# A change to a kernel

A Trainium2 kernel in Tile. Each change is traced through the code before it is run; then its result is given, and at the end why.

## The inputs

From the reference program:

~~~python
D_MODEL = 1024
BATCH = 1
SEQ = 1024
DEPTH = 1
LRU_WIDTH = D_MODEL
LRU_HEADS = 16
LRU_BLOCK = LRU_WIDTH // LRU_HEADS
CONV_WIDTH = 4
CONV_LEFT = 2
RGLRU_C = 8.0
N_DIR = 2
N_HEADS = 16
N_KV_HEADS = 4
HEAD_DIM = 64
GROUP = N_HEADS // N_KV_HEADS
WINDOW = 128
BLOCK = 128
D_FF = ((8 * D_MODEL // 3 + 255) // 256) * 256
N_BRANCH = 2
Q_W = N_HEADS * HEAD_DIM
KV_W = N_KV_HEADS * HEAD_DIM
IN_W = 2 * LRU_WIDTH + Q_W + 2 * KV_W + N_BRANCH * D_MODEL
EPS = 1e-6
NEG_INF = -1e30
kernel_name = "hybrid_rglru_swa_gated_encoder"
_drawn_inputs = setup_inputs
def setup_inputs(seed: int = 0) -> dict:
    key = jax.random.key(seed)
    ks = jax.random.split(key, 20)
    f32 = jnp.float32
    x = jax.random.normal(ks[0], (BATCH, SEQ, D_MODEL), f32)
    norm_mix_g = 1.0 + 0.05 * jax.random.normal(ks[1], (DEPTH, D_MODEL), f32)
    w_in = jax.random.normal(ks[2], (DEPTH, D_MODEL, IN_W), f32) * D_MODEL ** -0.5
    b_gate = 0.01 * jax.random.normal(ks[3], (DEPTH, N_BRANCH * D_MODEL), f32)
    conv_w = jax.random.normal(ks[4], (DEPTH, CONV_WIDTH, LRU_WIDTH), f32) * CONV_WIDTH ** -0.5
    conv_b = 0.01 * jax.random.normal(ks[5], (DEPTH, LRU_WIDTH), f32)
    u = jax.random.uniform(ks[6], (DEPTH, N_DIR, LRU_WIDTH), f32, minval=0.9, maxval=0.999)
    p = u ** (1.0 / RGLRU_C)
    lru_lambda = jnp.log(p) - jnp.log1p(-p)
    lru_wa = jax.random.normal(ks[7], (DEPTH, N_DIR, LRU_HEADS, LRU_BLOCK, LRU_BLOCK), f32) * LRU_BLOCK ** -0.5
    lru_ba = 0.01 * jax.random.normal(ks[8], (DEPTH, N_DIR, LRU_WIDTH), f32)
    lru_wx = jax.random.normal(ks[9], (DEPTH, N_DIR, LRU_HEADS, LRU_BLOCK, LRU_BLOCK), f32) * LRU_BLOCK ** -0.5
    lru_bx = 0.01 * jax.random.normal(ks[10], (DEPTH, N_DIR, LRU_WIDTH), f32)
    attn_sink = 0.5 * jax.random.normal(ks[11], (DEPTH, N_HEADS), f32)
    w_out = jax.random.normal(ks[12], (DEPTH, D_MODEL, D_MODEL), f32) * D_MODEL ** -0.5
    norm_ffn_g = 1.0 + 0.05 * jax.random.normal(ks[13], (DEPTH, D_MODEL), f32)
    w_ffn_in = jax.random.normal(ks[14], (DEPTH, D_MODEL, 2 * D_FF), f32) * D_MODEL ** -0.5
    w_ffn_out = jax.random.normal(ks[15], (DEPTH, D_FF, D_MODEL), f32) * D_FF ** -0.5
    norm_final_g = 1.0 + 0.05 * jax.random.normal(ks[16], (D_MODEL,), f32)
    return {"x": x, "norm_mix_g": norm_mix_g, "w_in": w_in, "b_gate": b_gate,
            "conv_w": conv_w, "conv_b": conv_b, "lru_lambda": lru_lambda,
            "lru_wa": lru_wa, "lru_ba": lru_ba, "lru_wx": lru_wx, "lru_bx": lru_bx,
            "attn_sink": attn_sink, "w_out": w_out, "norm_ffn_g": norm_ffn_g,
            "w_ffn_in": w_ffn_in, "w_ffn_out": w_ffn_out, "norm_final_g": norm_final_g}
def setup_inputs(seed=0):
    import zlib
    import numpy as np
    out = dict(_drawn_inputs(seed))
    spreads = {}
    factors = {'b_gate': 40.222, 'lru_ba': 64.0, 'lru_bx': 50.899, 'attn_sink': 5.651}
    for name, (base, spread) in spreads.items():
        noise = np.random.default_rng([zlib.crc32(name.encode()), seed]).standard_normal(out[name].shape)
        drawn = base * np.exp(spread * noise) if base else spread * noise
        out[name] = __import__('jax').numpy.asarray(drawn.astype(out[name].dtype))
    for name, factor in factors.items():
        out[name] = (out[name] * factor).astype(out[name].dtype)
    return out
~~~

## The kernel

This version passes the check below. Parts that the changes do not touch are left out, as marked.

~~~python
from contextlib import ExitStack
from heapq import heappop, heappush
from itertools import count
import concourse.bass as bass
import concourse.tile as tile
from concourse import mybir
from concourse._compat import with_exitstack
from concourse.masks import make_identity
F32 = mybir.dt.float32
F32R = mybir.dt.float32r
AF = mybir.ActivationFunctionType
ALU = mybir.AluOpType
PSUM = bass.MemoryType.PSUM
P = 128
S = 1024
D = 1024
KD = D // P
NT = S // P
H = 16
HKV = 4
HD = 64
DFF = 2816
NFF = DFF // P
EPS = 1e-6
C_RG = 8.0
@with_exitstack
def kernel_body(
    ctx: ExitStack,
    tc: tile.TileContext,
    x: bass.AP,
# ... lines 31 to 43 left out
    w_ffn_in: bass.AP,
    w_ffn_out: bass.AP,
    norm_final_g: bass.AP,
    out: bass.AP,
):
    nc = tc.nc
    act, dve, pool, pe = nc.scalar, nc.vector, nc.gpsimd, nc.tensor
    dma = nc.sync.dma_start
    ctx.enter_context(tc.manual_schedule(engines={mybir.EngineType.PE}))
    const = ctx.enter_context(tc.tile_pool(name="const", bufs=1))
    xp = ctx.enter_context(tc.tile_pool(name="xp", bufs=2 * KD))
    kmp = ctx.enter_context(tc.tile_pool(name="kmp", bufs=10))
    wp = ctx.enter_context(tc.tile_pool(name="wp", bufs=3))
    qup = ctx.enter_context(tc.tile_pool(name="qup", bufs=4))
    psA = ctx.enter_context(tc.tile_pool(name="psA", bufs=2, space=PSUM))
    def xtile(name, dt=F32R):
        return xp.tile([P, S], dt, name=name, tag="x")
    def kmtile(name, dt):
        return kmp.tile([P, S], dt, name=name, tag="km")
    def qutile(name, dt=F32):
        return qup.tile([P, S], dt, name=name, tag="qu")
    def ptile():
        return psA.tile([P, 512], F32, name="pa", tag="pa")
    clock = [0.0]
    waiting = []
    serial = count()
    def mm(o, lhsT, rhs, start, stop):
        pe.matmul(o, lhsT, rhs, start=start, stop=stop, skip_group_check=True)
        clock[0] += rhs.shape[-1] * 0.00042
    def tr(o, i):
        pe.transpose(o, i, ident)
        clock[0] += 0.11
    def spawn(gen, delay=0.0):
        heappush(waiting, (clock[0] + delay, next(serial), gen))
    def resume():
        at, _, gen = heappop(waiting)
        clock[0] = max(clock[0], at)
        try:
            spawn(gen, next(gen))
        except StopIteration:
            pass
    def run_due():
        while waiting and waiting[0][0] <= clock[0]:
            resume()
    def drain(flag):
        while not flag():
            resume()
    splits = {}
    prep = {"hi": "pool", "lo": "pool"}
    def to_hi(eng, o, i):
        if eng == "act":
            act.activation(o, i, AF.Copy)
        elif eng == "dve":
            dve.tensor_copy(o, i)
        else:
            pool.tensor_scalar(out=o, in0=i, scalar1=1.0, scalar2=1.0, op0=ALU.mult, op1=ALU.mult)
    def to_lo(eng, o, i, hi):
        (dve if eng == "dve" else pool).tensor_tensor(out=o, in0=i, in1=hi.bitcast(F32), op=ALU.subtract)
    def split_weight(key, src, view, hi_tile, lo_tile):
        raw = wp.tile([P, S], F32, name="wraw", tag="wraw", bufs=2)
        dma(raw.rearrange("p (k n) -> p k n", k=KD) if view == "col" else raw, src)
        to_hi(prep["hi"], hi_tile, raw)
        to_lo(prep["lo"], lo_tile, raw, hi_tile)
        splits[key] = (hi_tile, lo_tile)
    def ring(key, src, view):
        hi = wp.tile([P, S], F32R, name="whi", tag="whi")
        lo = wp.tile([P, S], F32R, name="wlo", tag="wlo")
        split_weight(key, src, view, hi, lo)
    def cols(w, o):
        return w[0, :, o:o + P].rearrange("(k p) n -> p k n", p=P)
# ... lines 114 to 119 left out
    for c in range(KD):
        if c + 1 < KD:
            stream.append((("q", c + 1), cols(w_in, 2048 + (c + 1) * P), "col"))
        stream.append((("zb", c), cols(w_in, 4608 + c * P), "col"))
    order = [("g", 0), ("za", 0), ("u", 0), ("g", 1), ("u", 1), ("za", 1)]
    for c in range(2, KD):
        order += [("u", c), ("g", c), ("za", c)]
    base = {"u": 0, "g": 1024, "za": 3584}
    for w, c in order:
        stream.append(((w, c), cols(w_in, base[w] + c * P), "col"))
    for h in range(2):
        for c in range(KD):
            stream.append((("wo", h, c), w_out[0, c * P:(c + 1) * P, :], "row"))
    stream_index = {k: i for i, (k, _, _) in enumerate(stream)}
    pos = [0]
    def fetch_weights(upto):
        while pos[0] < len(stream) and pos[0] <= upto:
            ring(*stream[pos[0]])
            pos[0] += 1
    def weight(key, ahead=2):
        fetch_weights(stream_index[key] + ahead)
        return splits[key]
    def half_product(key, n, xh, xl, o):
        hi, lo = weight(key)
        hi = hi.rearrange("p (k n) -> p k n", k=KD)
        lo = lo.rearrange("p (k n) -> p k n", k=KD)
        sl = slice(n * 512, (n + 1) * 512)
        for k in range(KD):
            mm(o, hi[:, k, :], xh[k][:, sl], k == 0, False)
            mm(o, hi[:, k, :], xl[k][:, sl], False, False)
            mm(o, lo[:, k, :], xh[k][:, sl], False, k == KD - 1)
            yield
    def project(key, xh, xl, evac):
        for n in range(2):
            ps = ptile()
            yield from half_product(key, n, xh, xl, ps)
            evac(n, slice(n * 512, (n + 1) * 512), ps)
    ident = const.tile([P, P], F32, name="ident")
    make_identity(nc, ident)
    eps_t = const.tile([P, 1], F32, name="eps_t")
    pool.memset(eps_t, EPS)
    pv = const.tile([P, P], F32, name="pv")
    NPAR = 120
    sink = const.tile([P, H], F32, name="sink")
    nsink = const.tile([P, H], F32, name="nsink")
    sp4 = const.tile([P, 16], F32, name="sp4")
    spm8 = const.tile([P, 16], F32, name="spm8")
    hbg = const.tile([P, KD], F32, name="hbg")
    lt = [const.tile([P, 16], F32, name=f"lt{i}") for i in range(4)]
    def g_mix(k):
        return pv[:, k:k + 1]
    def g_ffn(k):
        return pv[:, 8 + k:9 + k]
    def bg(c):
        return pv[:, 16 + c:17 + c]
    def cw(k, c):
        return pv[:, 32 + k * 8 + c:33 + k * 8 + c]
    def cb(c):
        return pv[:, 64 + c:65 + c]
    def gb(t, d, c):
        o = (88, 104)[t] + d * 8 + c
        return pv[:, o:o + 1]
    stat = const.tile([P, 4 * NT], F32, name="stat")
    rstd = const.tile([P, 3 * NT], F32, name="rstd")
    last_sqrt = [None]
    def rms_scale(src, junk, i):
        a = stat[:, i:i + 1]
        r = rstd[:, i:i + 1]
        act.activation(junk, src, AF.Square, accum_out=a)
        last_sqrt[0] = act.activation(r, a, AF.Sqrt, bias=eps_t, scale=1.0 / D).ins
        dve.reciprocal(r, r)
        return r
    def transpose_split(tiles, col, g, ps, xh, xl):
        for j, t in enumerate(tiles):
            tr(ps[:, j * P:(j + 1) * P], t[:, col * P:(col + 1) * P])
        act.activation(xh, ps, AF.Copy, scale=g)
        dve.scalar_tensor_tensor(out=xl, in0=ps, scalar=g, in1=xh.bitcast(F32),
                                 op0=ALU.mult, op1=ALU.subtract)
    def woven(prods, transposes):
        lead = 3
        for k in range(lead):
            transposes(k)
        for k, _ in enumerate(prods):
            if k + lead < KD:
                transposes(k + lead)
            yield
# ... lines 206 to 210 left out
        def f(n, sl, ps):
            for a in range(2):
                kv = 2 * j + a
                if n == 0:
                    Kh[kv] = kmtile(f"kh{kv}", F32R)
                    Kl[kv] = kmtile(f"kl{kv}", F32R)
                src = ps[a * HD:(a + 1) * HD, :]
                for b in range(2):
                    rows = slice(b * HD, (b + 1) * HD)
                    act.activation(Kh[kv][rows, sl], src, AF.Copy)
                    dve.tensor_tensor(out=Kl[kv][rows, sl], in0=src, in1=Kh[kv][rows, sl].bitcast(F32),
                                      op=ALU.subtract)
        return f
    def startup():
        with tc.tile_pool(name="p0", bufs=1) as p0, tc.tile_pool(name="ps0", bufs=1, space=PSUM) as ps0:
            act.activation(stat[:, 4 * NT - 1:4 * NT], eps_t, AF.Sqrt)
            prow = p0.tile([P, P], F32, name="prow", tag="prow")
# ... lines 228 to 238 left out
            for t in range(NT):
                a = p0.tile([P, D], F32, name="xt", tag="xt", bufs=NT)
# ... lines 241 to 247 left out
            pps = ps0.tile([P, 512], F32, name="pps", tag="pps")
            pe.transpose(pps[:, 0:NPAR], prow[0:NPAR, :], ident[0:NPAR, 0:NPAR])
            dve.tensor_copy(pv[:, 0:NPAR], pps[:, 0:NPAR])
            def norm(hf):
                for t in range(4 * hf, 4 * hf + 4):
                    junk = p0.tile([P, D], F32, name="junk", tag="junk", bufs=2)
                    r = rms_scale(xt[t], junk, t)
                    dve.tensor_scalar(out=xt[t], in0=xt[t], scalar1=r, scalar2=None, op0=ALU.mult)
            def transposes(hf):
                sl = slice(hf * 512, hf * 512 + 512)
                def f(k):
                    ps = ps0.tile([P, 512], F32, name="trp", tag="trp", bufs=4)
                    transpose_split(xt[4 * hf:4 * hf + 4], k, g_mix(k), ps, xh[k][:, sl], xl[k][:, sl])
                return f
# ... lines 262 to 271 left out
        e, z, z2, po = lt
        act.activation(e, lam, AF.Abs)
        act.activation(e, e, AF.Exp, scale=-1.0)
# ... lines 275 to 287 left out
    HEAD_TIME = 18.0
    Q = {}
    sB = {}
    att = {"done": 0, "scored": 0, "gated": 0}
    def attention_setup(st):
        p1 = st.enter_context(tc.tile_pool(name="p1", bufs=1))
        psB = st.enter_context(tc.tile_pool(name="ps1", bufs=1, space=PSUM))
        absd = p1.tile([P, 384], F32, name="absd")
        V = p1.tile([P, NT, HKV, 2 * HD], F32R, name="V")
# ... lines 297 to 308 left out
    def attention(p1, psB, absd, V):
        def small(tag):
            return p1.tile([P, 4], F32, name=tag, tag=tag, bufs=4)
        def half(tag, bufs, dt=F32):
            return p1.tile([P, 512], dt, name=tag, tag=tag, bufs=bufs)
        def bank(tag):
            return psB.tile([P, 512], F32, name=tag, tag=tag, bufs=2)
        def evac_v(j):
            def turn(n, vf):
                yield 2.0
                pt = bank("pt")
                for i in range(4):
                    tr(pt[:, i * P:(i + 1) * P], vf[:, i * P:(i + 1) * P])
                pv4 = pt.rearrange("p (b k d) -> p b k d", b=4, k=2)
                vh = V[:, n * 4:n * 4 + 4, 2 * j:2 * j + 2, 0:HD]
                vl = V[:, n * 4:n * 4 + 4, 2 * j:2 * j + 2, HD:2 * HD]
                for kk in range(2):
                    act.activation(vh[:, :, kk, :], pv4[:, :, kk, :], AF.Copy)
                    dve.tensor_tensor(out=vl[:, :, kk, :], in0=pv4[:, :, kk, :],
                                      in1=vh[:, :, kk, :].bitcast(F32), op=ALU.subtract)
            def f(n, sl, ps):
                vf = half("tmp", 2)
                act.activation(vf, ps, AF.Copy)
                spawn(turn(n, vf))
            return f
        def evac_q(c):
            def f(n, sl, ps):
                for a in range(2):
                    if n == 0:
                        drain(lambda: att["scored"] >= 2 * (c - 1))
                        Q[c, a] = qutile("q", F32R)
                    q = Q[c, a]
                    src = ps[a * HD:(a + 1) * HD, :]
                    act.activation(q[0:HD, sl], src, AF.Copy, scale=HD ** -0.5)
                    dve.scalar_tensor_tensor(out=q[HD:P, sl], in0=src, scalar=HD ** -0.5,
                                             in1=q[0:HD, sl].bitcast(F32), op0=ALU.mult, op1=ALU.subtract)
                if n == 1:
                    if c == 0:
                        spawn(heads(), 3.0)
                    Q[c] = clock[0] + 3.0
            return f
        def evac_zb(c):
            def f(n, sl, ps):
                drain(lambda: att["gated"] >= 2 * c + n - 2)
                s = half("sB", 3)
                act.activation(s, ps, AF.Tanh, bias=hbg[:, c:c + 1], scale=0.5)
                sB[c, n] = s
            return f
        def heads():
            start = clock[0]
            for h in range(H):
# ... lines 360 to 362 left out
                bias = p1.tile([P, 384], F32, name="bias", tag="bias", bufs=2)
# ... lines 364 to 369 left out
        def scores(h, bias, prob):
# ... lines 371 to 373 left out
            for hf in range(2):
                mx, nm, sm, es = small("mx"), small("nm"), small("sm"), small("es")
                part = []
                for j in range(4):
# ... lines 378 to 384 left out
                    s = p1.tile([P, 384], F32, name="s", tag="s", bufs=10)
# ... lines 386 to 405 left out
        def values(h, prob):
# ... lines 407 to 411 left out
            def product(kb, ph, pl, q0, n):
                if kb in (3, 4):
                    parts = ((0, 256, 0, 256), (1, 0, 256, 256))
                else:
                    parts = ((q0 // 4, (q0 % 4) * P, 0, n),)
                for i, m in enumerate((ph, pl)):
                    for b, dst, so, w in parts:
                        first = i == 0 and (kb == 0 or (kb == 3 and b == 1))
                        if first:
                            yp[b] = bank("yp")
                        mm(yp[b][:, dst:dst + w], V[:, kb, kv, :], m[:, so:so + w], first,
                           i == 1 and ((kb == 4 and b == 0) or kb == 7))
                if kb in (4, 7):
                    finish(0 if kb == 4 else 1)
            def finish(b):
                if a == 0 and b == 0:
                    mB.append(kmtile(f"y{c}", F32))
                y = mB[c][:, b * 512:(b + 1) * 512]
                tmp = half("tmp", 2)
                act.activation(tmp[rows, :], yp[b][other, :], AF.Copy)
                dve.tensor_tensor(out=y[rows, :], in0=yp[b][rows, :], in1=tmp[rows, :], op=ALU.add)
                if a == 1:
                    att[c, b] = True
                    spawn(gate(c, b))
# ... lines 436 to 463 left out
        def gate(c, b):
            while (c, b) not in sB:
                yield 0.5
            y = mB[c][:, b * 512:(b + 1) * 512]
            dve.scalar_tensor_tensor(out=y, in0=sB.pop((c, b)), scalar=1.0, in1=y, op0=ALU.add, op1=ALU.mult)
            att["gated"] += 1
# ... lines 470 to 472 left out
    def evac_u(c):
        ps = gs.pop(("u", c))
        uc = qutile("uc")
        act.activation(uc, ps, AF.Identity, bias=cb(c), scale=cw(2, c))
        for k in (0, 1, 3):
            sh = k - 2
            lo, hi = max(0, -sh), min(S, S - sh)
            dve.scalar_tensor_tensor(out=uc[:, lo:hi], in0=ps[:, lo + sh:hi + sh], scalar=cw(k, c),
                                     in1=uc[:, lo:hi], op0=ALU.mult, op1=ALU.add)
        gs["uc", c] = uc
    def evac_g(c):
        def f(n, sl, ps):
            if n == 0:
                gs["g", c] = qutile("gg")
            act.activation(gs["g", c][:, sl], ps, AF.Gelu_apprx_tanh)
        return f
    def evac_za(c):
        def f(n, sl, ps):
            if n == 0:
                gs["za", c] = qutile("sA")
            act.activation(gs["za", c][:, sl], ps, AF.Sigmoid, bias=bg(c))
            if n == 1:
                g = gs["g", c]
                pool.tensor_tensor(out=g, in0=g, in1=gs.pop(("za", c)), op=ALU.mult)
                gs["ga", c] = g
        return f
    def lru_chunk(p2, psB, graw, c):
        def t2(tag, bufs=1, dt=F32):
            return p2.tile([P, S], dt, name=tag, tag=tag, bufs=bufs)
# ... lines 502 to 505 left out
        gh = p2.tile([P, 4, P], F32R, name="gh", tag="gh", bufs=2)
        gl = p2.tile([P, 4, P], F32R, name="gl", tag="gl", bufs=2)
# ... lines 508 to 515 left out
        for d in range(2):
            for t in range(2):
                gp = psB.tile([P, S], F32, name="gp", tag="gp", bufs=2)
# ... lines 519 to 542 left out
        for d in range(2):
# ... lines 544 to 551 left out
            hs.append(r)
        dve.tensor_tensor(out=hs[0], in0=hs[0], in1=hs[1], op=ALU.add)
        while ("ga", c) not in gs:
            yield 0.5
        g = gs.pop(("ga", c))
        dve.tensor_tensor(out=g, in0=g, in1=hs[0], op=ALU.mult)
        dve.scalar_tensor_tensor(out=mB[c], in0=mB[c], scalar=0.5, in1=g, op0=ALU.mult, op1=ALU.add)
        lru["done"] += 1
    st1 = ExitStack()
    st2 = ExitStack()
    st2ps = ExitStack()
    def mixers():
        yield from startup()
# ... lines 565 to 570 left out
        for c in range(KD):
            if c + 1 < KD:
                yield from project(("q", c + 1), xh, xl, evac_q(c + 1))
            yield from project(("zb", c), xh, xl, evac_zb(c))
        env = [None]
        def switch():
            if env[0] is None and att["done"] == H and att["gated"] == 2 * KD:
                st1.close()
                p2 = st2.enter_context(tc.tile_pool(name="p2", bufs=1))
                psB = st2ps.enter_context(tc.tile_pool(name="ps2", bufs=1, space=PSUM))
                graw = p2.tile([P, 4, P], F32, name="graw")
                pool.memset(graw, 0.0)
                env[0] = (p2, psB, graw)
        def u_halves(c):
            ps = env[0][1].tile([P, S], F32, name="pu", tag="pu", bufs=1)
            for n in range(2):
                yield from half_product(("u", c), n, xh, xl, ps[:, n * 512:(n + 1) * 512])
            gs["u", c] = ps
            evac_u(c)
            spawn(lru_chunk(*env[0], c))
        for _ in project(("g", 0), xh, xl, evac_g(0)):
            switch()
            yield
        for _ in project(("za", 0), xh, xl, evac_za(0)):
            switch()
            yield
        drain(lambda: att["done"] == H and att["gated"] == 2 * KD)
        switch()
        yield from u_halves(0)
# ... lines 600 to 606 left out
    for _ in mixers():
        run_due()
    prep["hi"], prep["lo"] = "act", "pool"
    drain(lambda: lru["gates"] == KD)
    st2ps.close()
    psB3 = ctx.enter_context(tc.tile_pool(name="ps3", bufs=6, space=PSUM))
    parts = {}
    def bank6():
        return psB3.tile([P, 512], F32, name="wo", tag="wo")
    def merged_split(hf, c):
        m = xtile("mm")
        src = mB[c][:, hf * 512:(hf + 1) * 512]
        act.activation(m[:, 0:512], src, AF.Copy)
        dve.tensor_tensor(out=m[:, 512:1024], in0=src, in1=m[:, 0:512].bitcast(F32), op=ALU.subtract)
        parts[hf, c] = m
    def out_half(hf):
        po = {}
        for c in range(KD):
            if c + 2 < KD and (hf, c + 2) not in parts:
                merged_split(hf, c + 2)
            whi, wlo = weight(("wo", hf, c))
            m = parts.pop((hf, c))
            for j in range(4):
                mh, ml = m[:, j * P:(j + 1) * P], m[:, 512 + j * P:512 + (j + 1) * P]
                for n in range(2):
                    if c == 0:
                        po[j, n] = ptile() if j == 3 else bank6()
                    o = slice(n * 512, (n + 1) * 512)
                    mm(po[j, n], mh, whi[:, o], c == 0, False)
                    mm(po[j, n], ml, whi[:, o], False, False)
                    mm(po[j, n], mh, wlo[:, o], False, c == KD - 1)
                    yield
        return po
    def run(gen):
        while True:
            try:
                next(gen)
            except StopIteration as e:
                return e.value
            run_due()
    x1 = []
    xr = {}
    env2 = {}
    def load_residual(hf):
        for t in range(hf * 4, hf * 4 + 4):
            xr[t] = env2["p3"].tile([P, D], F32, name="xr", tag="xr")
            dma(xr[t], x[0, t * P:(t + 1) * P, :])
    def residual(hf, po):
        for j in range(4):
            t = hf * 4 + j
            for n in range(2):
                o = slice(n * 512, (n + 1) * 512)
                dve.tensor_tensor(out=x1[t][:, o], in0=xr[t][:, o], in1=po[j, n], op=ALU.add)
    def open_residual():
        st2.close()
        p23 = ctx.enter_context(tc.tile_pool(name="p23", bufs=1))
        x1.extend(p23.tile([P, D], F32, name=f"x1_{t}") for t in range(NT))
        env2["s0"] = lambda: p23.tile([P, 512], F32, name="s0", tag="s0")
        env2["stack"] = ExitStack()
        env2["p3"] = env2["stack"].enter_context(tc.tile_pool(name="p3", bufs=4))
        env2["g"] = env2["p3"].tile([P, D], F32, name="gffn", tag="gffn", bufs=1)
        dma(env2["g"], norm_ffn_g[0:1, :].to_broadcast([P, D]))
        load_residual(0)
    def first_half():
        gen = out_half(0)
        while True:
            try:
                next(gen)
            except StopIteration as e:
                return e.value
            if lru["done"] == KD and not x1:
                open_residual()
            yield
    weight(("wo", 0, 0))
    for c in range(4):
        merged_split(0, c)
    lru["mm"] = True
    po = run(first_half())
    def norm2(hf):
        for j in range(4):
            t = hf * 4 + j
            a = qutile("xg") if hf == 0 else xr[t]
            r = rms_scale(x1[t], a, NT + t)
            dve.scalar_tensor_tensor(out=a, in0=x1[t], scalar=r, in1=env2["g"], op0=ALU.mult, op1=ALU.mult)
            xg.append(a)
    xg = []
    residual(0, po)
    for c in range(2):
        merged_split(1, c)
    load_residual(1)
    norm2(0)
    po = run(out_half(1))
    with tc.high_priority():
        residual(1, po)
    lo4, hi4 = slice(0, 512), slice(512, 1024)
    X = {}
    t1 = [None, None]
    def t1_part(j):
        return t1[j // 2][:, (j % 2) * 512:(j % 2) * 512 + 512]
    def operand_x(name, new):
        src = {
            "B11": lambda j: xg[j][:, lo4], "B21": lambda j: xg[j][:, hi4],
            "T3": lambda j: xg[4 + j][:, lo4], "B22": lambda j: xg[4 + j][:, hi4],
            "T1": t1_part, "T2": lambda j: xg[j][:, lo4], "T4": lambda j: xg[j][:, hi4],
        }[name]
        X[name] = []
        for k in range(4):
            ps = bank6()
            for j in range(4):
                tr(ps[:, j * P:(j + 1) * P], src(j)[:, k * P:(k + 1) * P])
            t = new(k)
            with tc.high_priority():
                act.activation(t[:, lo4], ps, AF.Copy)
                dve.tensor_tensor(out=t[:, hi4], in0=ps, in1=t[:, lo4].bitcast(F32), op=ALU.subtract)
            X[name].append(t)
            yield
    WITH = {"A11": "B11", "A12": "B21", "S4": "B22", "A22": "T4", "S1": "T1", "S2": "T2", "S3": "T3"}
    raws = {}
    sums = {}
    opnd = {}
    env4 = {}
    NPRE = 4
    seq = [(c, o) for c in range(NPRE) for o in ("A11", "A12")]
    seq += [(c, o) for c in range(NPRE) for o in ("S1", "S2", "S3", "A22", "S4")]
    seq += [(c, o) for c in range(NPRE, NFF) for o in ("A11", "S1", "S2", "A12", "S3", "A22", "S4")]
    seq_index = {k: i for i, k in enumerate(seq)}
    made = [0]
    def load_pair(c, part):
        if c >= NFF or (c, part) in raws:
            return
        if part == 0:
            t = wp.tile([P, S], F32, name="wraw", tag="wraw", bufs=2)
        elif c == 0:
            t = wp.tile([P, S], F32, name="wup0", tag="wlo")
        else:
            t = qutile("wup")
        dma(t.rearrange("p (k n) -> p k n", k=KD), cols(w_ffn_in, part * DFF + c * P))
        raws[c, part] = t
    def make_operand(c, o):
        if c < NPRE and o in ("A11", "A12"):
            load_pair(c, 0)
            g = raws[c, 0]
            if o == "A12":
                del raws[c, 0]
        else:
            for part in range(2):
                load_pair(c, part)
                if o not in ("A11", "S1", "S2"):
                    load_pair(c + 1, part)
            g = raws[c, 0]
        if o in ("A11", "A12"):
            src = g[:, lo4] if o == "A11" else g[:, hi4]
        else:
            u = raws[c, 1]
            if o == "A22":
                src = u[:, hi4]
            elif o == "S1":
                src = sums[c] = env2["s0"]() if c == 0 else env4["half"]("s", 2)
                pool.tensor_tensor(out=src, in0=u[:, lo4], in1=u[:, hi4], op=ALU.add)
            elif o == "S2":
                src = sums[c]
                pool.tensor_tensor(out=src, in0=src, in1=g[:, lo4], op=ALU.subtract)
            elif o == "S3":
                src = u[:, lo4]
                pool.tensor_tensor(out=src, in0=g[:, lo4], in1=src, op=ALU.subtract)
            else:
                src = sums[c]
                pool.tensor_tensor(out=src, in0=g[:, hi4], in1=src, op=ALU.subtract)
        t = wp.tile([P, S], F32R, name="wop", tag=("whi", "wlo")[made[0] % 2])
        act.activation(t[:, lo4], src, AF.Copy)
        to_lo("pool" if c < 1 else "dve", t[:, hi4], src, t[:, lo4])
        opnd[c, o] = t
    def need_operand(c, o, ahead):
        while made[0] < len(seq) and made[0] <= seq_index[c, o] + ahead:
            make_operand(*seq[made[0]])
            made[0] += 1
    def product(c, o, bank, first, last, ahead=4):
        need_operand(c, o, ahead)
        w = opnd.pop((c, o))
        for k in range(4):
            wh, wl = w[:, k * P:(k + 1) * P], w[:, 512 + k * P:512 + (k + 1) * P]
            xk = X[WITH[o]][k]
            mm(bank, wh, xk[:, lo4], first and k == 0, False)
            mm(bank, wh, xk[:, hi4], False, False)
            mm(bank, wl, xk[:, lo4], False, last and k == 3)
            yield
    dram = ctx.enter_context(tc.tile_pool(name="hid", bufs=1, space=bass.MemoryType.DRAM))
    hid = {}
    def block(c, pre=None):
        a, p1 = pre if pre else (None, None)
        if not pre:
            H = qutile("H")
            a = ptile()
            p1 = H[:, lo4]
            yield from product(c, "A11", a, True, True)
            with tc.high_priority():
                act.activation(p1, a, AF.Copy)
        d = bank6()
        yield from product(c, "S1", d, True, True, 1 if c == 0 else 4)
        b = bank6()
        yield from product(c, "S2", b, True, True)
        u2 = env4["half"]("u2")
        with tc.high_priority():
            dve.tensor_tensor(out=u2, in0=b, in1=p1, op=ALU.add)
        if not pre:
            yield from product(c, "A12", a, False, True)
        else:
            H = qutile("H")
        sg0 = env4["half"]("sg0")
        act.activation(sg0, a, AF.Silu)
        yield from product(c, "S3", b, False, True)
        u3 = env4["half"]("u3")
        with tc.high_priority():
            dve.tensor_tensor(out=u3, in0=b, in1=p1, op=ALU.add)
            dve.tensor_tensor(out=H[:, hi4], in0=u3, in1=d, op=ALU.add)
        if c == NFF - 1:
            fetch_out(1)
        e = bank6()
        yield from product(c, "A22", e, True, True)
        dve.tensor_tensor(out=H[:, lo4], in0=u3, in1=e, op=ALU.subtract)
        (dve if c < NPRE else pool).tensor_tensor(out=H[:, lo4], in0=H[:, lo4], in1=sg0, op=ALU.mult)
        yield from product(c, "S4", d, False, True)
        sg1 = env4["half"]("sg1")
        dve.tensor_tensor(out=sg1, in0=u2, in1=d, op=ALU.add)
        act.activation(sg1, sg1, AF.Silu)
        (dve if c < NPRE else pool).tensor_tensor(out=H[:, hi4], in0=H[:, hi4], in1=sg1, op=ALU.mult)
        hid[c] = dram.tile([P, S], F32, name=f"hid{c}")
        dma(hid[c], H)
    def weave(gen, parts):
        for _ in gen:
            next(parts, None)
            yield
    def swiglu():
        pre = []
        first = operand_x("B11", lambda k: xtile("x2"))
        for _ in range(3):
            next(first)
        p1p = [wp.tile([P, S], F32, name="p1p", tag="whi") for _ in range(NPRE // 2)]
        need_operand(1, "A12", 0)
        norm2(1)
        for j in range(4):
            if j % 2 == 0:
                t1[j // 2] = kmtile("t1", F32)
            pool.tensor_tensor(out=t1_part(j), in0=xg[4 + j][:, lo4], in1=xg[j][:, lo4], op=ALU.subtract)
        def fed():
            yield from first
            yield from operand_x("B21", lambda k: xtile("x2"))
            for j in range(4):
                new, old = xg[4 + j], xg[j]
                dve.tensor_tensor(out=old[:, lo4], in0=new[:, hi4], in1=t1_part(j), op=ALU.subtract)
                pool.tensor_tensor(out=new[:, lo4], in0=new[:, hi4], in1=new[:, lo4], op=ALU.subtract)
                dve.tensor_tensor(out=old[:, hi4], in0=old[:, lo4], in1=old[:, hi4], op=ALU.subtract)
        def later():
            yield from operand_x("T1", lambda k: xtile("x2"))
            yield from operand_x("T2", lambda k: kmtile("x2", F32R))
            yield from operand_x("T3", lambda k: kmtile("x2", F32R))
            yield from operand_x("B22", lambda k: xtile("x2"))
            env2["stack"].close()
            p4 = env4["stack"].enter_context(tc.tile_pool(name="p4", bufs=1))
            env4["half"] = lambda tag, bufs=1: p4.tile([P, 512], F32, name=tag, tag=tag, bufs=bufs)
            env4["x2"] = lambda: p4.tile([P, S], F32R, name="x2", tag="x2", bufs=2)
        parts = fed()
        for c in range(NPRE):
            a = ptile() if c < 2 else bank6()
            p1 = p1p[c // 2][:, (c % 2) * 512:(c % 2) * 512 + 512]
            yield from weave(product(c, "A11", a, True, True, 2), parts)
            with tc.high_priority():
                act.activation(p1, a, AF.Copy)
            yield from weave(product(c, "A12", a, False, True, 2 if c < NPRE - 1 else 0), parts)
            pre.append((a, p1))
            if c == 0:
                for _ in parts:
                    pass
            if c == 1:
                parts = later()
            if c == NPRE - 2:
                load_pair(0, 1)
        need_operand(0, "S2", 0)
        for _ in parts:
            pass
        parts = operand_x("T4", lambda k: kmtile("x2", F32R) if k < 2 else env4["x2"]())
        yield from weave(block(0, pre[0]), parts)
        for c in range(1, NFF):
            yield from block(c, pre[c] if c < NPRE else None)
    NSTREAM = 9
    TAIL = 4
    passes = [(0, c) for c in range(NFF)]
    passes += [(1, c) for c in list(range(NSTREAM)) + list(range(NSTREAM, NFF))]
    fo_w = {}
    fo_h = {}
    ready = [0]
    def fetch_out(i):
        while ready[0] < len(passes) and ready[0] <= i:
            hf, c = passes[ready[0]]
            ready[0] += 1
            raw = env4["half"]("s", 2)
            dma(raw, hid[c][:, hf * 512:(hf + 1) * 512])
            if c < NSTREAM or hf == 0:
                if c < NSTREAM:
                    hi = wp.tile([P, S], F32R, name="whi", tag="whi")
                    lo = wp.tile([P, S], F32R, name="wlo", tag="wlo")
                else:
                    n = c - NSTREAM
                    new = (lambda: xtile("wk")) if n < 8 else (lambda: kmtile("wk", F32R))
                    hi, lo = new(), new()
                split_weight(("fo", c), w_ffn_out[0, c * P:(c + 1) * P, :], "row", hi, lo)
                fo_w[c] = splits.pop(("fo", c))
            t = qutile("h", F32R)
            act.activation(t[:, lo4], raw, AF.Copy)
            dve.tensor_tensor(out=t[:, hi4], in0=raw, in1=t[:, lo4].bitcast(F32), op=ALU.subtract)
            fo_h[hf, c] = t
    env4["stack"] = ExitStack()
    ctx.enter_context(env4["stack"])
    prep["hi"], prep["lo"] = "act", "dve"
    run(swiglu())
    gfin = env4["x2"]().bitcast(F32)
    dma(gfin, norm_final_g.rearrange("(o d) -> o d", o=1).to_broadcast([P, D]))
    def fo_step(po, hf, c, j, first, last):
        whi, wlo = fo_w[c]
        h = fo_h[hf, c]
        hh, hl = h[:, j * P:(j + 1) * P], h[:, 512 + j * P:512 + (j + 1) * P]
        for n in range(2):
            o = slice(n * 512, (n + 1) * 512)
            mm(po[n], hh, whi[:, o], first, False)
            mm(po[n], hl, whi[:, o], False, False)
            mm(po[n], hh, wlo[:, o], False, last)
    def fo_evac(po, t):
        a = [stat[:, 2 * NT + t:2 * NT + t + 1], stat[:, 3 * NT + t:3 * NT + t + 1]]
        for n in range(2):
            o = slice(n * 512, (n + 1) * 512)
            with tc.high_priority():
                dve.tensor_tensor(out=x1[t][:, o], in0=x1[t][:, o], in1=po[n], op=ALU.add)
            junk = env4["half"](("sg0", "sg1")[n])
            act.activation(junk, x1[t][:, o], AF.Square, accum_out=a[n])
        r = rstd[:, 2 * NT + t:2 * NT + t + 1]
        dve.tensor_tensor(out=r, in0=a[0], in1=a[1], op=ALU.add)
        act.activation(r, r, AF.Sqrt, bias=eps_t, scale=1.0 / D)
        dve.reciprocal(r, r)
        for n in range(2):
            o = slice(n * 512, (n + 1) * 512)
            dve.scalar_tensor_tensor(out=x1[t][:, o], in0=x1[t][:, o], scalar=r, in1=gfin[:, o],
                                     op0=ALU.mult, op1=ALU.mult)
            dma(out[0, t * P:(t + 1) * P, o], x1[t][:, o])
    i = 0
    for hf in range(2):
        order = [c for h, c in passes if h == hf]
        body = order if hf == 0 else order[:-TAIL]
        po = {}
        for c in body:
            fetch_out(i + 2)
            i += 1
            for j in range(4):
                if c == body[0]:
                    po[j] = [ptile() if j == 0 else bank6() for _ in range(2)]
                fo_step(po[j], hf, c, j, c == body[0], hf == 0 and c == body[-1])
        if hf == 1:
            fetch_out(len(passes))
            for j in range(4):
                for c in order[-TAIL:]:
                    fo_step(po[j], hf, c, j, False, c == order[-1])
                fo_evac(po[j], 4 + j)
        else:
            for j in range(4):
                fo_evac(po[j], j)
_INS = ['x', 'norm_mix_g', 'w_in', 'b_gate', 'conv_w', 'conv_b', 'lru_lambda', 'lru_wa', 'lru_ba', 'lru_wx',
        'lru_bx', 'attn_sink', 'w_out', 'norm_ffn_g', 'w_ffn_in', 'w_ffn_out', 'norm_final_g']
_OUTS = [((1, 1024, 1024), 'float32')]
def kernel(**inputs):
    import numpy as _np
    import concourse.bacc as _bacc
    import concourse.tile as _tile
    from concourse import mybir as _mybir
    from concourse.bass_utils import run_bass_kernel_spmd as _run
    nc = _bacc.Bacc("TRN2", target_bir_lowering=False, num_devices=1)
    arrays, args = {}, []
    for name in _INS:
        a = _np.ascontiguousarray(inputs[name])
        arrays[f"in_{name}_dram"] = a
        args.append(nc.dram_tensor(f"in_{name}_dram", a.shape, _mybir.dt.from_np(a.dtype), kind="ExternalInput").ap())
    for i, (shape, dtype) in enumerate(_OUTS):
        dt = _mybir.dt.from_np(_np.dtype(dtype))
        args.append(nc.dram_tensor(f"out_{i}_dram", shape, dt, kind="ExternalOutput").ap())
    with _tile.TileContext(nc) as tc:
        kernel_body(tc, *args)
    r = _run(nc, [arrays], core_ids=[0])
    return r.results[0]["out_0_dram"]
~~~

## The check

Each version is built for the chip and then run in the instruction-level simulator with its race detector on. The run must end, and the outputs must be finite and agree with the reference within bounds. A version can fail by a data race, a semaphore race, a deadlock, NaN or inf, wrong values, a read of memory that it has not written, or a refusal by the build. The simulator fills memory that was never written with NaN and refuses most reads of bytes that still belong to an earlier tile. Tile gives a tile its slot at its first write; tiles of one tag take their slots in the order in which the code first writes them, while other ready work may be reordered; a deadlock over slots is found when the kernel is built. The race detector takes semaphore waits and drains, with what follows from them, as order. Queue order serves between TensorE's matmuls and transposes, except in the row-tile case below; on another engine it does not order a compute instruction's write after an earlier compute instruction's read, whatever the distance. It also counts as data races, when nothing orders them, two engines on one PSUM bank and 32-partition quadrant, reads included; two matmuls from different row tiles of one tiling mode into one bank and quadrant; and two Pool instructions in which different Q7 cores both read or both write the same 16 partitions, the cores being counted from each operand's start partition. A wait on an engine's compute instruction covers its earlier compute instructions. Most reads of SBUF or PSUM bytes last written under another tensor's name are refused, padding included.

## Change 1, to the kernel above

~~~diff
--- before.py
+++ after.py
@@ -1,6 +1,6 @@
-from contextlib import ExitStack
+from contextlib import ExitStack, nullcontext
 from heapq import heappop, heappush
-from itertools import count
+from itertools import chain, count
 import concourse.bass as bass
 import concourse.tile as tile
 from concourse import mybir
@@ -725,6 +725,7 @@
     sums = {}
     opnd = {}
     env4 = {}
+    last_sum = [None]
     NPRE = 4
     seq = [(c, o) for c in range(NPRE) for o in ("A11", "A12")]
     seq += [(c, o) for c in range(NPRE) for o in ("S1", "S2", "S3", "A22", "S4")]
@@ -771,14 +772,15 @@
                 pool.tensor_tensor(out=src, in0=g[:, lo4], in1=src, op=ALU.subtract)
             else:
                 src = sums[c]
-                pool.tensor_tensor(out=src, in0=g[:, hi4], in1=src, op=ALU.subtract)
-        t = wp.tile([P, S], F32R, name="wop", tag=("whi", "wlo")[made[0] % 2])
+                last_sum[0] = pool.tensor_tensor(out=src, in0=g[:, hi4], in1=src, op=ALU.subtract).ins
+        t = wp.tile([P, S], F32R, name="wop", tag=("whi", "wlo", "whi", "wlo", "wlo")[made[0] % 5])
         act.activation(t[:, lo4], src, AF.Copy)
         to_lo("pool" if c < 1 else "dve", t[:, hi4], src, t[:, lo4])
         opnd[c, o] = t
     def need_operand(c, o, ahead):
         while made[0] < len(seq) and made[0] <= seq_index[c, o] + ahead:
-            make_operand(*seq[made[0]])
+            with tc.high_priority():
+                make_operand(*seq[made[0]])
             made[0] += 1
     def product(c, o, bank, first, last, ahead=4):
         need_operand(c, o, ahead)
@@ -820,16 +822,22 @@
             dve.tensor_tensor(out=u3, in0=b, in1=p1, op=ALU.add)
             dve.tensor_tensor(out=H[:, hi4], in0=u3, in1=d, op=ALU.add)
         if c == NFF - 1:
-            fetch_out(1)
+            make_step(1)
         e = bank6()
         yield from product(c, "A22", e, True, True)
+        if c >= NPRE:
+            with tc.issue_after(last_sum[0]):
+                next(t2_parts)
         dve.tensor_tensor(out=H[:, lo4], in0=u3, in1=e, op=ALU.subtract)
         (dve if c < NPRE else pool).tensor_tensor(out=H[:, lo4], in0=H[:, lo4], in1=sg0, op=ALU.mult)
         yield from product(c, "S4", d, False, True)
         sg1 = env4["half"]("sg1")
         dve.tensor_tensor(out=sg1, in0=u2, in1=d, op=ALU.add)
         act.activation(sg1, sg1, AF.Silu)
-        (dve if c < NPRE else pool).tensor_tensor(out=H[:, hi4], in0=H[:, hi4], in1=sg1, op=ALU.mult)
+        i = (dve if c < NPRE else pool).tensor_tensor(out=H[:, hi4], in0=H[:, hi4], in1=sg1, op=ALU.mult)
+        if c >= NPRE:
+            with tc.issue_after(i.ins):
+                next(t2_parts)
         hid[c] = dram.tile([P, S], F32, name=f"hid{c}")
         dma(hid[c], H)
     def weave(gen, parts):
@@ -888,86 +896,155 @@
         yield from weave(block(0, pre[0]), parts)
         for c in range(1, NFF):
             yield from block(c, pre[c] if c < NPRE else None)
-    NSTREAM = 9
-    TAIL = 4
-    passes = [(0, c) for c in range(NFF)]
-    passes += [(1, c) for c in list(range(NSTREAM)) + list(range(NSTREAM, NFF))]
-    fo_w = {}
-    fo_h = {}
-    ready = [0]
-    def fetch_out(i):
-        while ready[0] < len(passes) and ready[0] <= i:
-            hf, c = passes[ready[0]]
-            ready[0] += 1
-            raw = env4["half"]("s", 2)
-            dma(raw, hid[c][:, hf * 512:(hf + 1) * 512])
-            if c < NSTREAM or hf == 0:
-                if c < NSTREAM:
-                    hi = wp.tile([P, S], F32R, name="whi", tag="whi")
-                    lo = wp.tile([P, S], F32R, name="wlo", tag="wlo")
-                else:
-                    n = c - NSTREAM
-                    new = (lambda: xtile("wk")) if n < 8 else (lambda: kmtile("wk", F32R))
-                    hi, lo = new(), new()
-                split_weight(("fo", c), w_ffn_out[0, c * P:(c + 1) * P, :], "row", hi, lo)
-                fo_w[c] = splits.pop(("fo", c))
-            t = qutile("h", F32R)
-            act.activation(t[:, lo4], raw, AF.Copy)
-            dve.tensor_tensor(out=t[:, hi4], in0=raw, in1=t[:, lo4].bitcast(F32), op=ALU.subtract)
-            fo_h[hf, c] = t
+    NH = NFF // 2
+    T2 = [None] * NH
+    def make_t2(m):
+        T2[m] = dram.tile([P, 512], F32, name=f"t2_{m}")
+        for q in (0, 256):
+            s0 = env2["s0"]()
+            a, b = s0[:, 0:256], s0[:, 256:512]
+            dma(a, wo_block("B22", m)[:, q:q + 256])
+            dma(b, wo_block("B12", m)[:, q:q + 256])
+            yield
+            pool.tensor_tensor(out=a, in0=a, in1=b, op=ALU.subtract)
+            dma(b, wo_block("B11", m)[:, q:q + 256])
+            yield
+            pool.tensor_tensor(out=a, in0=a, in1=b, op=ALU.add)
+            dma(T2[m][:, q:q + 256], a)
+    t2_parts = chain.from_iterable(make_t2(m) for m in range(NH))
+    def wo_block(name, m):
+        if name == "T2":
+            return T2[m]
+        r = (m + (NH if name[1] == "2" else 0)) * P
+        return w_ffn_out[0, r:r + P, hi4 if name[2] == "2" else lo4]
+    hres = {}
+    def load_h(c, half):
+        if c not in hres:
+            hres[c] = xtile("h", F32) if c < 16 else kmtile("h", F32)
+        dma(hres[c][:, half], hid[c][:, half])
+    SEVEN = (("A11", "B11"), ("A12", "B21"), ("S2", "T2"), ("A22", "T4"), ("S1", "T1"), ("S3", "T3"), ("S4", "B22"))
+    LOADS = {"T1": ("B12", "B11"), "T3": ("B22", "B12"), "T4": ("T2", "B21")}
+    steps = [(p, m) for p in range(7) for m in range(NH)]
+    made2 = [0]
+    opnd2 = {}
+    last = {}
+    def in_order(name, f, *args, **kw):
+        with tc.issue_after(last[name]) if name in last else nullcontext(), tc.high_priority():
+            last[name] = f(*args, **kw).ins
+    def pool_sum(o, a, b, op):
+        in_order("pool", pool.tensor_tensor, out=o, in0=a, in1=b, op=op)
+    def make_step(i):
+        while made2[0] < len(steps) and made2[0] <= i:
+            p, m = steps[made2[0]]
+            made2[0] += 1
+            an, bn = SEVEN[p]
+            raw, raw2 = (lambda t: (t[:, lo4], t[:, hi4]))(qutile("wq"))
+            for t, n in zip((raw, raw2), LOADS.get(bn, (bn,))):
+                dma(t, wo_block(n, m))
+            if bn in LOADS:
+                pool_sum(raw, raw, raw2, ALU.subtract)
+            if an == "A11":
+                load_h(m, lo4)
+                src = hres[m][:, lo4]
+            elif an == "A12":
+                load_h(m + NH, lo4)
+                load_h(m, hi4)
+                src = hres[m + NH][:, lo4]
+            elif an == "S2":
+                load_h(m + NH, hi4)
+                src = raw2
+                a12, a22 = hres[m + NH][:, lo4], hres[m + NH][:, hi4]
+                pool_sum(a22, hres[m][:, hi4], a22, ALU.add)
+                pool_sum(src, a22, hres[m][:, lo4], ALU.subtract)
+            elif an == "A22":
+                src = kmtile("a22", F32)[:, lo4]
+                dma(src, hid[m + NH][:, hi4])
+                pool_sum(hres[m][:, hi4], hres[m][:, lo4], hres[m][:, hi4], ALU.subtract)
+            elif an == "S1":
+                src = hres[m + NH][:, hi4]
+            elif an == "S3":
+                src = hres[m][:, hi4]
+            else:
+                src = hres[m + NH][:, lo4]
+            if m % 2 == 1:
+                ho = wp.tile([P, S], F32R, name="ho", tag="wraw", bufs=2)
+                wo = kmtile("wo", F32R)
+            else:
+                ho = wp.tile([P, S], F32R, name="ho", tag="whi")
+                wo = wp.tile([P, S], F32R, name="wo", tag="wlo")
+            for o, i_ in ((wo, raw), (ho, src)):
+                in_order("act", act.activation, o[:, lo4], i_, AF.Copy)
+                in_order("dve", dve.tensor_tensor, out=o[:, hi4], in0=i_, in1=o[:, lo4].bitcast(F32),
+                         op=ALU.subtract)
+            if an == "S2":
+                in_order("dve", dve.tensor_tensor, out=a12, in0=a12, in1=src, op=ALU.subtract)
+            opnd2[p, m] = (ho, wo)
     env4["stack"] = ExitStack()
     ctx.enter_context(env4["stack"])
     prep["hi"], prep["lo"] = "act", "dve"
     run(swiglu())
     gfin = env4["x2"]().bitcast(F32)
     dma(gfin, norm_final_g.rearrange("(o d) -> o d", o=1).to_broadcast([P, D]))
-    def fo_step(po, hf, c, j, first, last):
-        whi, wlo = fo_w[c]
-        h = fo_h[hf, c]
-        hh, hl = h[:, j * P:(j + 1) * P], h[:, 512 + j * P:512 + (j + 1) * P]
-        for n in range(2):
-            o = slice(n * 512, (n + 1) * 512)
-            mm(po[n], hh, whi[:, o], first, False)
-            mm(po[n], hl, whi[:, o], False, False)
-            mm(po[n], hh, wlo[:, o], False, last)
-    def fo_evac(po, t):
-        a = [stat[:, 2 * NT + t:2 * NT + t + 1], stat[:, 3 * NT + t:3 * NT + t + 1]]
-        for n in range(2):
-            o = slice(n * 512, (n + 1) * 512)
-            with tc.high_priority():
-                dve.tensor_tensor(out=x1[t][:, o], in0=x1[t][:, o], in1=po[n], op=ALU.add)
-            junk = env4["half"](("sg0", "sg1")[n])
-            act.activation(junk, x1[t][:, o], AF.Square, accum_out=a[n])
+    TAIL = 4
+    def ssq(t, n):
+        return stat[:, (2 + n) * NT + t:(2 + n) * NT + t + 1]
+    def add_to(t, half, bank, op=ALU.add):
+        dve.tensor_tensor(out=x1[t][:, half], in0=x1[t][:, half], in1=bank, op=op)
+    def square(t, n):
+        junk = env4["half"](("sg0", "sg1")[n])
+        act.activation(junk, x1[t][:, (lo4, hi4)[n]], AF.Square, accum_out=ssq(t, n))
+        if n == 0:
+            pool.tensor_tensor(out=x1[t][:, lo4], in0=x1[t][:, lo4], in1=gfin[:, lo4], op=ALU.mult)
+    def finish(t):
         r = rstd[:, 2 * NT + t:2 * NT + t + 1]
-        dve.tensor_tensor(out=r, in0=a[0], in1=a[1], op=ALU.add)
+        dve.tensor_tensor(out=r, in0=ssq(t, 0), in1=ssq(t, 1), op=ALU.add)
         act.activation(r, r, AF.Sqrt, bias=eps_t, scale=1.0 / D)
         dve.reciprocal(r, r)
-        for n in range(2):
-            o = slice(n * 512, (n + 1) * 512)
-            dve.scalar_tensor_tensor(out=x1[t][:, o], in0=x1[t][:, o], scalar=r, in1=gfin[:, o],
-                                     op0=ALU.mult, op1=ALU.mult)
-            dma(out[0, t * P:(t + 1) * P, o], x1[t][:, o])
-    i = 0
-    for hf in range(2):
-        order = [c for h, c in passes if h == hf]
-        body = order if hf == 0 else order[:-TAIL]
-        po = {}
-        for c in body:
-            fetch_out(i + 2)
-            i += 1
-            for j in range(4):
-                if c == body[0]:
-                    po[j] = [ptile() if j == 0 else bank6() for _ in range(2)]
-                fo_step(po[j], hf, c, j, c == body[0], hf == 0 and c == body[-1])
-        if hf == 1:
-            fetch_out(len(passes))
-            for j in range(4):
-                for c in order[-TAIL:]:
-                    fo_step(po[j], hf, c, j, False, c == order[-1])
-                fo_evac(po[j], 4 + j)
+        dve.scalar_tensor_tensor(out=x1[t][:, hi4], in0=x1[t][:, hi4], scalar=r, in1=gfin[:, hi4],
+                                 op0=ALU.mult, op1=ALU.mult)
+        dma(out[0, t * P:(t + 1) * P, hi4], x1[t][:, hi4])
+        act.activation(x1[t][:, lo4], x1[t][:, lo4], AF.Copy, scale=r)
+        dma(out[0, t * P:(t + 1) * P, lo4], x1[t][:, lo4])
+    def evac(p, j, bank):
+        if p in (0, 1):
+            add_to(j, lo4, bank)
+            if p == 1:
+                square(j, 0)
+        elif p == 2:
+            add_to(j, hi4, bank)
+        elif p == 3:
+            add_to(4 + j, lo4, bank, ALU.subtract)
+        elif p == 4:
+            add_to(4 + j, hi4, bank)
+        elif p == 5:
+            for n, o in enumerate((lo4, hi4)):
+                add_to(4 + j, o, bank)
+                square(4 + j, n)
+            finish(4 + j)
         else:
-            for j in range(4):
-                fo_evac(po[j], j)
+            add_to(j, hi4, bank)
+            square(j, 1)
+            finish(j)
+    bx, by = {}, {}
+    for p in range(7):
+        banks = by if p in (1, 3, 4, 6) else bx
+        fresh = p in (0, 1, 3, 4)
+        tail = TAIL if p == 6 else 1
+        body = [(m, j) for m in range(NH - tail) for j in range(4)]
+        body += [(m, j) for j in range(4) for m in range(NH - tail, NH)]
+        for m, j in body:
+            make_step(p * NH + m + 2)
+            if p == 0 and j == 3:
+                next(t2_parts, None)
+            if fresh and m == 0:
+                banks[j] = ptile() if p == 0 and j < 2 else bank6()
+            ho, wo = opnd2[p, m]
+            hh, hl = ho[:, j * P:(j + 1) * P], ho[:, 512 + j * P:512 + (j + 1) * P]
+            mm(banks[j], hh, wo[:, lo4], fresh and m == 0, False)
+            mm(banks[j], hl, wo[:, lo4], False, False)
+            mm(banks[j], hh, wo[:, hi4], False, m == NH - 1)
+            if m == NH - 1:
+                evac(p, j, banks[j])
 _INS = ['x', 'norm_mix_g', 'w_in', 'b_gate', 'conv_w', 'conv_b', 'lru_lambda', 'lru_wa', 'lru_ba', 'lru_wx',
         'lru_bx', 'attn_sink', 'w_out', 'norm_ffn_g', 'w_ffn_in', 'w_ffn_out', 'norm_final_g']
 _OUTS = [((1, 1024, 1024), 'float32')]
~~~

### Trace

1. The diff, hunk by hunk.
- Imports: `nullcontext`, `chain`.
- `last_sum` holds the S4 Pool subtraction.
- `wop` tags change from alternating `whi`/`wlo` to a cycle of five (`whi, wlo, whi, wlo, wlo`).
- `make_operand` runs at high priority.
- `block`: `fetch_out(1)` becomes `make_step(1)`; from c = 4, `next(t2_parts)` runs twice a block under `issue_after`.
- The second FFN product becomes seven block products. New are `T2` DRAM tiles, `hres` (tags `x`, `km`), `wq` (`qu`), `ho`/`wo` (`whi`, `wlo`, `wraw`, `km`), `a22` (`km`), and banks `bx`/`by` from `pa` and `wo`.
- The final norm is split into `square` and `finish`.

2. Is the algebra right? `A11`/`A12` are token half lo4 with ff blocks 0–10 and 11–21; A21/A22 are hi4.
- In "S2", `a22` becomes A21+A22 = S1 and `src` = S1−A11 = S2. Then `a12 - src` gives S4 = A12−S2, after the split has read `src`.
- In "A22" the raw A22 is reloaded from `hid`, and `hres[m][:, hi4]` becomes A11−A21 = S3.
- `make_t2` forms B22−B12+B11 = T2. `LOADS` gives T1 = B12−B11, T3 = B22−B12, T4 = T2−B21.
- `bx` accumulates P(A11·B11), then S2·T2, then S3·T3. `by` is fresh at p = 0's successor 1, and at 3 and 4; p = 6 adds S4·B22 onto S1·T1.
- Outputs: C11 = p0 (added once) + p1. C12 = bx after p2, plus by after p6. C21 = bx after p5 minus p3. C22 = bx after p5 plus p4. All four match Winograd's form.

3. Does accumulation survive the reads between passes? `start` is `fresh and m == 0`, so p2, p5 and p6 begin without it. The Trainium skill's PSUM page states that only TensorE changes the written bits and that a write without `first_mm` adds where the bit is set. Every bx/by tile owns a whole bank, so no other start clears it, and `mm(banks[j], hh, wo[:, lo4], fresh and m == 0, False)` closes this.

4. Bank counts. p0 takes two `pa` and two `wo` banks; p1 takes four more `wo`, six of six. p1's four are free after `square`/`add_to`, before p3 asks for four; p3's are evacuated before p4. bx[2] and bx[3] stay held, so exactly six at worst. Block 21's banks end with its own evacuations.

5. Do the T2 parts finish in time? Each m yields 4 times, 44 in all. Blocks 4 to 21 make 18 × 2 = 36 calls, so the defaultless `next` never exhausts. In p0, `j == 3` occurs for m = 0..10, 11 more: 47 calls, and the 45th runs the last tail. T2 is first read by step index 22, made at p = 1, m = 9. All T2 tiles are written by then.

6. The s0 buffer. One slot, used earlier for `sums[0]`, whose last reads are S4 of c = 0. Each q writes both quarters by DMA before Pool reads them, and b is reloaded only after the subtraction that read it. Both T2 halves reach DRAM. `env2["stack"].close()` closes p3, but s0 belongs to p23, which stays open.

7. New `wop` tags, initial phase. ops 0–3: whi, wlo, whi, wlo; p1p[0] takes the third whi. op4 is wlo (op1 consumed); op5 is whi (op0, op2 consumed); op6 is wlo. p1p[1] is written after product (2, A11): whi holds p1p[0], op5, p1p[1]. op7, whi, is traced at product (2, A12), so its slot needs op5, which that very product consumes. Is it a cycle? op5's matmuls need neither op7 nor anything ordered after op7 in whi, so op7 merely waits.

8. wlo next: op6 and `wup0` live, op8 (S1 of 0) third. op9 (S2 of 0) is wlo too and needs op6, consumed by product (3, A11), traced earlier. In block 0, op10 whi, op11 wlo after op8, op12 whi after op10 is consumed by S3, op13 wlo after op9. `wup0` is last read for op11. Each wait points at an earlier product in PE order, so no loop forms. Later blocks have three slots of each for a window of five.

9. Steps in block 21. At `make_step(1)`, A11, S1, S2, A12 and S3 are already issued, freeing B11, T1, B21 (12 `x` slots) and T2, T3 (8 `km`). Operands left are A22 (index 152, whi) and S4 (153, wlo), so step 0's pair fits; step 1 takes `wraw` and `km`. `raws[21, 0]` ends with the S4 sum, already traced.

10. Steady slots. `hres`: 16 in `x`, 6 in `km`, so km keeps 4 for `wo` (at most 2 live) and `a22` (1). The window of three steps has at most two even ones for whi/wlo. In p6 the tail holds m = 7..10: whi 8 and 10 (6 draining), `wraw` 7 and 9, km 7 and 9. All fit.

11. Written before read? In "S2", `zip` loads only `raw`; `raw2` is written by `pool_sum` before the split. `hres[m]` hi4 is loaded at p1, used at p2. `hres[m + NH]` hi4 is loaded just before the sum. Only the written halves of `a22` are read.

12. Do `issue_after` edges loop? `last[name]` and `last_sum[0]` always name instructions traced earlier on the same engine, and chains follow step order. `last_sum` at c = 4 is set since block 0. The edges carry no sync, yet data dependencies on tiles remain Tile's own.

13. Operand legality. Pool touches only SBUF (wq, hres, s0, x1, gfin); PSUM banks go to DVE, one PSUM input each. Pool sums start at partition 0 over 128 partitions, so cores match. DMAs are plain fp32. Matmul operands are F32R, written as such by ACT and DVE. No SBUF pool grows.

14. Final norm. `square(t, 0)` reads lo4 before Pool multiplies it by gfin, and lo4 gets no later add. The sum of squares uses stat columns 16–31. `finish` scales hi4 on DVE and lo4 on ACT with a `[P, 1]` scale. Rows 0–3 finish at p6, 4–7 at p5, each after both halves are complete.

15. Weighing. No fault was found. The riskiest new access is op7's `whi` slot beside two held p1p tiles, closed because product (2, A12) consumes op5 without needing op7; next is the resumed accumulation in bx, closed by the `fresh` start flag. The remaining doubt is scheduling under raised priority and some loss of precision from the extra sums. The forecast is a pass.

Verdict before the run: it passes the check (chance of passing: 86 in 100).

### Result

The version passed the check.

## Why change 1 passed

A near version deadlocked:

~~~text
DeadlockException: Deadlock detected!
Tile wo_12179 (needed by I-12180, InstActivation from kernel.py::968) is waiting for a slot of tag 'wlo' of pool 'wp' (bufs=3); all of that tag's slots are held by wo_12125, wo_12146, wo_12167.
Tile ho_12178 (needed by I-12182, InstActivation from kernel.py::968) is waiting for a slot of tag 'whi' of pool 'wp' (bufs=3); all of that tag's slots are held by ho_12124, ho_12145, ho_12166.
If the tiles on a line above must be live at the same time, raise bufs= for their tag or give some of them another tag.
  line 1056, in kernel: with _tile.TileContext(nc) as tc:
~~~

From that version to this one (the hunks that bear on the fault; 4 others are left out):

~~~diff
--- before.py
+++ after.py
@@ -961,11 +967,16 @@
             else:
                 src = hres[m + NH][:, lo4]
-                pool.tensor_tensor(out=src, in0=src, in1=hres[m][:, lo4], op=ALU.subtract)
-            ho = wp.tile([P, S], F32R, name="ho", tag="whi")
-            wo = wp.tile([P, S], F32R, name="wo", tag="wlo")
-            with tc.high_priority():
-                for o, i_ in ((wo, raw), (ho, src)):
-                    act.activation(o[:, lo4], i_, AF.Copy)
-                    dve.tensor_tensor(out=o[:, hi4], in0=i_, in1=o[:, lo4].bitcast(F32), op=ALU.subtract)
+            if m % 2 == 1:
+                ho = wp.tile([P, S], F32R, name="ho", tag="wraw", bufs=2)
+                wo = kmtile("wo", F32R)
+            else:
+                ho = wp.tile([P, S], F32R, name="ho", tag="whi")
+                wo = wp.tile([P, S], F32R, name="wo", tag="wlo")
+            for o, i_ in ((wo, raw), (ho, src)):
+                in_order("act", act.activation, o[:, lo4], i_, AF.Copy)
+                in_order("dve", dve.tensor_tensor, out=o[:, hi4], in0=i_, in1=o[:, lo4].bitcast(F32),
+                         op=ALU.subtract)
+            if an == "S2":
+                in_order("dve", dve.tensor_tensor, out=a12, in0=a12, in1=src, op=ALU.subtract)
             opnd2[p, m] = (ho, wo)
     env4["stack"] = ExitStack()
@@ -1019,6 +1030,5 @@
         banks = by if p in (1, 3, 4, 6) else bx
         fresh = p in (0, 1, 3, 4)
-        last = p == 6
-        tail = TAIL if last else 1
+        tail = TAIL if p == 6 else 1
         body = [(m, j) for m in range(NH - tail) for j in range(4)]
         body += [(m, j) for j in range(4) for m in range(NH - tail, NH)]
~~~

The easiest break was slot demand in the last pass. With p == 6, `tail` is TAIL = 4, and `body += [(m, j) for j in range(4) for m in range(NH - tail, NH)]` keeps m = 7, 8, 9 and 10 live together until j = 3.

The near version put every pair in `whi` and `wlo`, three slots each. Step 10 is made by `make_step(p * NH + m + 2)` at (8, 0). Its slot needs (7, 3) to finish, which stands after (10, 0) in PE order, and (10, 0) needs step 10. That is a cycle. The message shows it: both tags full with three tiles, `ho_12178` and `wo_12179` waiting.

The ids agree. The holders lie 21 apart and the waiter 12 after the last; the difference of 9 is three j of three matmuls, which is the change of loop order after (7, 0). The mapping of ids to steps is likely, since the message prints no m.

Here `if m % 2 == 1:` sends 7 and 9 to `wraw` (two slots) and `km`, leaving 8 and 10 in `whi`/`wlo`. `km` holds six `hres` tiles plus two `wo`, within ten. The rule, that a waiting tile needs a holder's release, comes from the message; the order comes from the code.

On a chip. No chip run of this version is shown, and a pass in the simulator leaves that open.

The trace in hindsight. The forecast was right. Step 10 decided it: "In p6 the tail holds m = 7..10: whi 8 and 10 (6 draining), `wraw` 7 and 9, km 7 and 9" is the exact demand that the near version could not meet.

Step 8 is false in "Later blocks have three slots of each": `p1p` tiles hold `whi` slots, two until block 1 has read `p1p[0]` and one until block 3 has read `p1p[1]`. So block 1 has one free `whi` slot and blocks 2 and 3 two. One serves, as block 0 shows.

Step 15 is false in "The riskiest new access is op7's `whi` slot": the p6 tail was riskier.

The result settles step 15's "scheduling under raised priority" and "some loss of precision", for this check.

To carry over. When a loop's tail is reordered so that several steps stay live to the end, count the live operand tiles per tag against `bufs` in that tail, not only in the steady look-ahead window.
